# A change to a kernel

A Trainium2 kernel in Tile. Each change is traced through the code before it is run; then its result is given, and at the end why.

## The inputs

From the reference program:

~~~python
D_MODEL = 2048
BATCH = 1
SEQ = 256
DEPTH = 2
GRID_W = 64
CTX_LEN = 256
HEAD_DIM = 128
N_Q_HEADS = 8
N_KV_HEADS = 2
Q_PER_KV = N_Q_HEADS // N_KV_HEADS
ATTN_W = N_Q_HEADS * HEAD_DIM
KV_W = N_KV_HEADS * HEAD_DIM
Q_BLOCK = 128
ATTN_SCALE = HEAD_DIM ** -0.5
ROPE_THETA = 10000.0
AXIS_DIM = HEAD_DIM // 2
N_FREQ = AXIS_DIM // 2
CONV_CH = 1024
CONV_WIDTH = 31
CHUNK = 128
SGU_W = D_MODEL
SGU_GROUPS = 8
SGU_GW = SGU_W // SGU_GROUPS
EV_SPLITS = [KV_W, 2 * KV_W, 2 * KV_W + ATTN_W, 2 * KV_W + 2 * ATTN_W,
             2 * KV_W + 2 * ATTN_W + 2 * CONV_CH]
EV_IN = 2 * KV_W + 2 * ATTN_W + 3 * CONV_CH
EV_MIX = ATTN_W + CONV_CH
OD_IN = 3 * SGU_W
N_EVEN = (DEPTH + 1) // 2
N_ODD = DEPTH // 2
EPS = 1e-6
kernel_name = "hybrid_gqa_conformer_sgu_prefix_block"
_first_inputs = setup_inputs
_narrow_inputs = setup_inputs
~~~

The reference program's inputs, by name, type and shape:

~~~text
x: float32 [1, 256, 2048]
c: float32 [1, 2048]
ctx: float32 [1, 256, 2048]
c_ctx: float32 [2048]
ada_w: float32 [2, 2048, 6144]
ada_b: float32 [2, 6144]
norm_g: float32 [2, 2048]
ev_w_in: float32 [1, 2048, 5632]
ev_q_norm: float32 [1, 128]
ev_k_norm: float32 [1, 128]
ev_dw_w: float32 [1, 31, 1024]
ev_dw_b: float32 [1, 1024]
ev_ln_g: float32 [1, 1024]
ev_ln_b: float32 [1, 1024]
ev_w_out: float32 [1, 2048, 2048]
od_w_in: float32 [1, 2048, 6144]
od_ln_g: float32 [1, 2048]
od_ln_b: float32 [1, 2048]
od_ws: float32 [1, 8, 128, 128]
od_bs: float32 [1, 8, 128]
od_w_out: float32 [1, 2048, 2048]
final_g: float32 [2048]
~~~

## The kernel

This version passes the check below. Parts that the changes do not touch are left out, as marked.

~~~python
# ... lines 1 to 3 stand in the diff
import concourse.tile as tile
from concourse import mybir
from concourse.masks import make_identity
from concourse._compat import with_exitstack
F32 = mybir.dt.float32
F32R = mybir.dt.float32r
AF = mybir.ActivationFunctionType
ALU = mybir.AluOpType
AX = mybir.AxisListType
D = 2048
NKB = 16
T = 256
# ... lines 16 to 21 left out
SMALL = {}
_off = 0
for _n, _w in (
    ("ada_b", 96), ("norm_g", 32), ("dw_w", 8 * CW), ("dw_b", 8), ("ln_g", 8), ("ln_b", 8),
    ("od_ln_g", 16), ("od_ln_b", 16), ("final_g", 16), ("cos", 128), ("sin", 128),
):
# ... lines 28 to 43 stand in the diff
    tc: tile.TileContext,
    xT_d: bass.AP,
    cT_d: bass.AP,
    rows_d: bass.AP,
# ... lines 48 to 54 stand in the diff
    w_uz: bass.AP,
    w_out1: bass.AP,
    wsT_d: bass.AP,
    out_d: bass.AP,
):
# ... lines 60 to 70 stand in the diff
    nc.sync.dma_start(rows, rows_d)
    ccol = con.tile([128, NKB, 32], F32, name="ccol")
    nc.gpsimd.memset(ccol, 0.0)
# ... lines 74 to 79 stand in the diff
        o, tot = SMALL[n]
        return small[:, o + i : o + i + (tot if w is None else w)]
    ident = con.tile([128, 128], F32, name="ident")
    make_identity(nc, ident)
    onesD = con.tile([128, 32], F32, name="onesD")
    nc.vector.memset(onesD, 1.0 / D)
    onesC = con.tile([128, 32], F32, name="onesC")
# ... lines 87 to 89 left out
    epsc = con.tile([128, 1], F32, name="epsc")
    nc.vector.memset(epsc, EPS)
    rowh = con.tile([10, 128], F32R, name="rowh")
    rowl = con.tile([10, 128], F32R, name="rowl")
    nc.vector.tensor_copy(rowh, rows)
# ... lines 95 to 103 stand in the diff
        nc.vector.memset(q4[32 * g : 32 * g + 1, :], 1.0)
    def colsum(p, ones, src, n, tot):
        g = n % 4
        nc.tensor.matmul(p[32 * g : 32 * g + 32, :T], ones, src, start=n < 4, stop=n >= tot - 4, tile_position=(0, 32 * g))
    def colsum_all(p):
        r = tmp.tile([128, T], F32, tag="adar", name="csum", bufs=1)
        nc.scalar.copy(r, p[:, :T])
# ... lines 111 to 116 stand in the diff
    xh = [s8(f"xT{i}") for i in range(2)]
    def load_x():
        for i in range(2):
            nc.sync.dma_start(xh[i], xT_d[:, i * 8 : (i + 1) * 8, :])
    def xb(kb):
        return xh[kb // 8][:, kb % 8, :]
    modv = [con.tile([128, 3, NKB], F32, name=f"modv{i}") for i in range(2)]
    modc = con.tile([128, 2, NKB], F32, name="modc")
    class Job:
# ... lines 126 to 131 stand in the diff
        for u in range(NKB // nk):
            jb = Job()
# ... lines 134 to 141 stand in the diff
                for a in range(nk):
                    kb = u * nk + a
                    for g in range(4):
                        nc.tensor.matmul(st8["p"][32 * g : 32 * g + 32, :w], ccol[:, kb, :],
                                         jb.raw[:, a, g * w : (g + 1) * w], start=kb == 0, stop=kb == NKB - 1,
                                         tile_position=(0, 32 * g))
                if u == NKB // nk - 1:
                    ada_fin(l, c0, cw, st8["p"])
            jb.load, jb.split, jb.mm = load, lambda: None, mm
            js.append(jb)
        return js
    def ada_fin(l, c0, cw, p):
        w = cw // 4
# ... lines 155 to 161 stand in the diff
        for i in range(2 if l == 0 and kind < 2 else 1):
            dst = (modc if i else modv[l])[:, kind, k0 : k0 + 4 * nb].rearrange("p (g b) -> p g b", b=nb)
            src = pt[:, : nb * 128].rearrange("p (b g x) -> p g b x", g=4, x=32)[:, :, :, i]
            ab = sm("ada_b", l * 48 + c0 // 128, 4 * nb).rearrange("p (g b) -> p g b", b=nb)
            nc.vector.tensor_tensor(out=dst, in0=src, in1=ab, op=ALU.add)
# ... lines 167 to 181 stand in the diff
            eng.tensor_tensor(out=jb.lo.rearrange("p a b -> p (a b)"), in0=jb.raw, in1=hv.bitcast(F32),
# ... lines 183 to 209 stand in the diff
        for n, kp in enumerate(kps):
            def mmf(jb, kp=kp, n=n):
                if n == 0:
                    for i in range(len(hs)):
                        accs[i] = bank("acc")
                for i, (h, ch) in enumerate(hs):
                    for kt in range(2):
                        hh, hl = h(kp * 2 + kt)
                        sl = slice(ch * 128, ch * 128 + 128)
                        s0 = n == 0 and kt == 0
                        s1 = n == len(kps) - 1 and kt == 1
                        nc.tensor.matmul(accs[i], hh[:, sl], jb.hi[:, kt, :], start=s0, stop=False)
                        nc.tensor.matmul(accs[i], hh[:, sl], jb.lo[:, kt, :], start=False, stop=False)
                        nc.tensor.matmul(accs[i], hl[:, sl], jb.hi[:, kt, :], start=False, stop=s1)
                if n == len(kps) - 1:
                    for i in range(len(hs)):
                        post(i, accs[i])
            jobs.append(w_job(src_f(kp), 512, mmf))
    def hook(fn):
        jb = Job()
        jb.kind = "H"
        jb.load = jb.split = lambda: None
        jb.mm = fn
        return jb
    def rms_rB(src_half, name):
        pr = bank("rms")
        for i in range(2):
            sq = s8("sq")
            nc.scalar.activation(sq, src_half[i], AF.Square)
            for k in range(8):
                colsum(pr, onesD, sq[:, k, :], i * 8 + k, 16)
        pr = colsum_all(pr)
# ... lines 242 to 267 stand in the diff
        st["rx"] = rms_rB(xh, "rB0")
    def load_ctx():
        st["cx"] = [s8(f"cT{i}") for i in range(2)]
        for i in range(2):
            nc.sync.dma_start(st["cx"][i], cT_d[:, i * 8 : (i + 1) * 8, :])
# ... lines 273 to 291 stand in the diff
            out.append(x)
            want = (i + 1) * len(b) // len(a)
            out.extend(b[n:want])
# ... lines 295 to 338 stand in the diff
            cv[f"p{i // 2}"] = bank("conv")
        p = cv[f"p{i // 2}"]
        for n in range(t0, t1):
            t = TAPS[n]
            w = sm("dw_w", i * CW + t, 1)
# ... lines 344 to 346 left out
            if n == 0:
                nc.vector.tensor_scalar(out=o, in0=y, scalar1=w, scalar2=sm("dw_b", i, 1), op0=ALU.mult, op1=ALU.add)
            else:
                nc.vector.scalar_tensor_tensor(out=o, in0=y, scalar=w, in1=o, op0=ALU.mult, op1=ALU.add)
# ... lines 351 to 389 stand in the diff
            def post_a(a, i=i, da=da):
                part(da, a, g)
            def post_b(a, i=i, da=da, db=db):
                part(db, a, g)
                if last:
                    cv["g"] = gaT
                    nc.scalar.activation(db, db, AF.Sigmoid)
                    nc.vector.tensor_tensor(out=da, in0=da, in1=db, op=ALU.mult)
# ... lines 398 to 407 stand in the diff
    knb = con.tile([128, 128], F32, name="knb")
    pb = bank("knb_p")
    bcast(pb[:, :128], 1)
    nc.scalar.copy(knb, pb[:, :128])
    rtab = {}
    for nm, g in (("q", qnb), ("k", knb)):
        tt = con.tile([128, 2, 4, 64], F32, name=f"rt_{nm}")
        rtab[nm] = tt
        for c in range(2):
            co, si = sm("cos", c * 64, 64), sm("sin", c * 64, 64)
            for n, (gg, cs) in enumerate(((0, co), (1, si), (0, si), (1, co))):
                nc.vector.tensor_tensor(out=tt[:, c, n, :], in0=g[:, gg * 64 : gg * 64 + 64], in1=cs, op=ALU.mult)
    def rope(dst, src, nm, c, nh):
        def tb(n):
            return rtab[nm][:, c, n : n + 1, :].broadcast_to([128, nh, 64])
# ... lines 423 to 435 stand in the diff
            junk = tmp.tile([128, 128], F32, tag="sqj", name="sqj", bufs=1)
            nc.scalar.activation(junk, src[:, h * 128 : (h + 1) * 128], AF.Square, scale=HD ** -0.5,
                                 accum_out=ssq[:, h : h + 1])
        rsqrt(ssq, ssq)
        if mul is not None:
            nc.vector.tensor_scalar(out=ssq, in0=ssq, scalar1=mul, scalar2=None, op0=ALU.mult)
        return ssq
# ... lines 443 to 453 stand in the diff
            rope(kr, s3, "k", i, 2)
        else:
            nc.vector.tensor_tensor(out=kr, in0=s3, in1=knb.unsqueeze(1).broadcast_to([128, 2, 128]), op=ALU.mult)
        pt = bank("ktp")
        for h in range(2):
            nc.tensor.transpose(pt[:, h * 128 : (h + 1) * 128], kr[:, h, :], ident)
        nc.scalar.copy(at["kT"][:, :, i * 128 : (i + 1) * 128], pt[:, :256].rearrange("p (h k) -> p h k", h=2))
    def rope_q(i, cg):
        if "qT" not in at:
            at["qT"] = s8("qT", (NQ, T))
            at["rq"] = {}
        src = q_sb[:, i, cg * 512 : (cg + 1) * 512]
        at["rq"][i, cg] = head_rstd(src, 4, "qss", HD ** -0.5)
        qr = tmp.tile([128, 4, 128], F32, tag="P", name="qr", bufs=3)
        rope(qr, src.rearrange("p (h d) -> p h d", h=4), "q", i, 4)
        pt = bank("qtp")
        for h in range(4):
            nc.tensor.transpose(pt[:, h * 128 : (h + 1) * 128], qr[:, h, :], ident)
        nc.scalar.copy(at["qT"][:, cg * 4 : cg * 4 + 4, i * 128 : (i + 1) * 128],
                       pt.rearrange("p (h k) -> p h k", h=4))
    def attn_head(kvh, c, hq):
        h = kvh * 4 + hq
        S = bank("S")
# ... lines 477 to 482 left out
        nc.scalar.activation(P, S, AF.Exp, bias=mx[:, 1:2], scale=rq, accum_out=mx[:, 2:3])
# ... lines 484 to 486 left out
    def attn_tr(kvh, c, hq):
# ... lines 488 to 491 left out
        for kc in range(4):
            nc.tensor.transpose(pt[:, kc * 128 : (kc + 1) * 128], P[:, kc * 128 : (kc + 1) * 128], ident)
        nc.scalar.copy(at["PT"][:, :, hq, :], pt.rearrange("p (c q) -> p c q", c=4))
    def attn_pv(kvh, c):
        if "mix" not in at:
# ... lines 497 to 507 stand in the diff
        for p in range(2):
            s = slice(p * 4, p * 4 + 4)
            split_act(at["mix"][:, s, :], at["h"][0][:, s, :], at["h"][1][:, s, :])
    def attn_steps():
        out = []
        todo = [(kvh, c, hq) for kvh in range(NKV) for c in range(2) for hq in range(4)]
        for n in range(len(todo) + 2):
            if n < len(todo):
                out.append(lambda n=n: attn_head(*todo[n]))
            if n >= 2:
                out.append(lambda n=n: attn_tr(*todo[n - 2]))
                if n % 4 == 1:
                    out.append(("za", lambda n=n: attn_pv(*todo[n - 2][:2])))
        out.append(("za", attn_fin))
        return out
# ... lines 523 to 525 left out
    def out_part(w, l, h, fin, kbs, last):
        segs = []
        for cg in range(8):
            js = []
            def post(a, cg=cg):
                for b in range(2):
                    kb = 2 * cg + b
                    nc.vector.scalar_tensor_tensor(out=xb(kb), in0=a[:, b * T : (b + 1) * T],
                                                   scalar=modv[l][:, 2, kb : kb + 1], in1=xb(kb), op0=ALU.mult,
# ... lines 535 to 541 stand in the diff
    def rms_acc(key):
        def fin(cg):
            if cg == 0:
                l1[key] = bank("rms1")
# ... lines 546 to 551 stand in the diff
    def rstd_of(key, name):
        rB = tmp.tile([128, T], F32, tag="rB", name=name, bufs=2)
        rsqrt(rB, colsum_all(l1[key])[:, :T])
        return rB
    def prep1():
# ... lines 557 to 562 left out
    def h1(kb):
        a, b = l1["h"][kb // 8]
        return a[:, kb % 8, :], b[:, kb % 8, :]
    def v_part():
        js = []
        for cg in range(4):
            def post(i, a, cg=cg):
                if cg == 0:
                    l1[f"v{i}"] = s8(f"v{i}", (2048,))
                    l1[f"st{i}"] = con.tile([128, 4, 6], F32, name=f"bst{i}")
# ... lines 573 to 585 left out
    def sgu_const():
# ... lines 587 to 591 left out
        for j in range(2):
            pb = bank("bs_p")
# ... lines 594 to 601 left out
    def sgu_mixed(i):
        if i % 4 == 0:
            l1[f"m{i // 4}"] = s8(f"m{i // 4}")
        pm = bank("sgu")
# ... lines 606 to 619 left out
    def u_part():
        js = []
        for i in range(8):
            def post(a, i=i):
                ub = tmp.tile([128, 2, T], F32, tag="sg", name="ub", bufs=3)
                nc.scalar.activation(ub.rearrange("p a b -> p (a b)"), a, AF.Gelu_apprx_tanh)
# ... lines 626 to 632 stand in the diff
        for i in range(8):
            def post(a, i=i):
                if i % 4 == 0:
                    l1[f"mh{i // 4}"] = (s8("m1h", dt=F32R), s8("m1l", dt=F32R))
                zb = tmp.tile([128, 2, T], F32, tag="sg", name="zb", bufs=3)
                nc.scalar.activation(zb.rearrange("p a b -> p (a b)"), a, AF.Silu)
                s = slice((2 * i) % 8, (2 * i) % 8 + 2)
                m = l1[f"m{i // 4}"][:, s, :]
# ... lines 641 to 647 stand in the diff
        return a[:, kb % 8, :], b[:, kb % 8, :]
    def final():
        rB = rstd_of("r2", "rB2")
        for g in range(4):
# ... lines 652 to 660 stand in the diff
        jb.key = key
        return jb
    def drain(key, n=None):
        k = 0
        while side[key] and (n is None or k < n):
            s = side[key].pop(0)
# ... lines 667 to 700 stand in the diff
    deadline, n = {}, 0
    for j in plan:
        if j.kind == "H":
            if hasattr(j, "key"):
# ... lines 705 to 708 left out
    for j in plan:
# ... lines 710 to 716 left out
        while ns < len(work) and ns < p + SA:
            if id(work[ns]) in pos:
                work[ns].split()
            ns += 1
        j.mm()
        if j.kind == "W":
# ... lines 723 to 729 stand in the diff
def _rows4(w):
    k, c = w.shape
    return np.ascontiguousarray(
        w.reshape(k // 512, 4, 128, c // 256, 256).transpose(3, 0, 2, 1, 4).reshape(c // 256, k // 512, 128, 1024))
def _rows2(w):
    k, c = w.shape
    return np.ascontiguousarray(
        w.reshape(k // 256, 2, 128, c // 512, 512).transpose(3, 0, 2, 1, 4).reshape(c // 512, k // 256, 128, 1024))
def _cols(v):
    return np.ascontiguousarray(v.reshape(-1, 128).T)
def _layout(i):
# ... lines 741 to 747 left out
    w_in = a["ev_w_in"][0][:, perm]
# ... lines 749 to 754 left out
    parts = {
# ... lines 756 to 763 left out
    ccol = np.stack([a["c"][0].reshape(NKB, 128).T, a["c_ctx"].reshape(NKB, 128).T], axis=-1)
    def xt(x):
        return np.ascontiguousarray(x.T.reshape(NKB, 128, T).transpose(1, 0, 2))
    od = a["od_w_in"][0]
# ... lines 768 to 775 stand in the diff
        "wsT": np.ascontiguousarray(a["od_ws"][0].transpose(2, 0, 1)),
    }
def kernel(**inputs):
    import concourse.bacc as bacc
    from concourse.bass_utils import run_bass_kernel_spmd
    arrays = _layout(inputs)
    nc = bacc.Bacc("TRN2", target_bir_lowering=False, num_devices=1)
# ... lines 783 to 789 stand in the diff
    return np.ascontiguousarray(np.asarray(o).transpose(1, 0, 2).reshape(D, T).T)[None]
~~~

## The check

Each version is built for the chip and then run in the instruction-level simulator with its race detector on. The run must end, and the outputs must be finite and agree with the reference within bounds. A version can fail by a data race, a semaphore race, a deadlock, NaN or inf, wrong values, a read of memory that it has not written, or a refusal by the build. The simulator fills memory that was never written with NaN and refuses most reads of bytes that still belong to an earlier tile. Tile gives a tile its slot at its first write; tiles of one tag take their slots in the order in which the code first writes them, while other ready work may be reordered; a deadlock over slots is found when the kernel is built. The race detector takes semaphore waits and drains, with what follows from them, as order. Queue order serves between TensorE's matmuls and transposes, except in the row-tile case below; on another engine it does not order a compute instruction's write after an earlier compute instruction's read, whatever the distance. It also counts as data races, when nothing orders them, two engines on one PSUM bank and 32-partition quadrant, reads included; two matmuls from different row tiles of one tiling mode into one bank and quadrant; and two Pool instructions in which different Q7 cores both read or both write the same 16 partitions, the cores being counted from each operand's start partition. A wait on an engine's compute instruction covers its earlier compute instructions. Most reads of SBUF or PSUM bytes last written under another tensor's name are refused, padding included.

## Change 1, to the kernel above

~~~diff
--- before.py
+++ after.py
@@ -1,3 +1,4 @@
+import math
 from contextlib import ExitStack
 import numpy as np
 import concourse.bass as bass
@@ -28,16 +29,27 @@
     SMALL[_n] = (_off, _w)
     _off += _w
 SMALL_W = _off
-RW = 8
+RE = lambda nc: nc.vector
+BANKS = {"acc": "a", "S": "s", "conv": "m", "ada": "m"}
+BUFS = {"a": 4, "s": 1, "m": 3}
+ZG = ()
+P2 = 3
+RW = 7
 LA = 8
 SA = 3
 POOL = 4
-P0 = 66
-P1 = 104
+P0 = 60
+P1 = 116
 NG = 4
-G = 4
-XTRA = 8
-GK = NKB // G
+F0 = 0
+F1 = 16
+PACE = 1.3
+GROUPS = ((0, 2), (2, 2), (4, 4), (8, 4), (12, 4))
+G = len(GROUPS)
+XTRA = (0, 0, 0, 0)
+TSET = ((1, 3072), (1, 4096), (1, 5120))
+NCOLS = [(l, c) for l in range(2) for c in range(0, 6144, 256) if (l, c // 1024 * 1024) not in TSET]
+NOFF = {lc: 256 * n for n, lc in enumerate(NCOLS)}
 @with_exitstack
 def backbone_kernel(
     ctx: ExitStack,
@@ -48,7 +60,10 @@
     ccol_d: bass.AP,
     small_d: bass.AP,
     ada_d: bass.AP,
-    w_kvq: bass.AP,
+    adat_d: bass.AP,
+    crow_d: bass.AP,
+    w_kv: bass.AP,
+    w_q: bass.AP,
     w_gate: bass.AP,
     w_out0: bass.AP,
     w_v: bass.AP,
@@ -60,11 +75,12 @@
     nc = tc.nc
     con = ctx.enter_context(tc.tile_pool(name="con", bufs=1))
     ring = ctx.enter_context(tc.tile_pool(name="ring", bufs=3))
-    big = ctx.enter_context(tc.tile_pool(name="big", bufs=13))
+    big = ctx.enter_context(tc.tile_pool(name="big", bufs=14))
     tmp = ctx.enter_context(tc.tile_pool(name="tmp", bufs=2))
     psum = ctx.enter_context(tc.tile_pool(name="psum", bufs=8, space=bass.MemoryType.PSUM))
     def bank(name):
-        return psum.tile([128, 512], F32, tag="b", name=name)
+        tag = BANKS.get(name, "m")
+        return psum.tile([128, 512], F32, tag=tag, name=name, bufs=BUFS[tag])
     def s8(name, shape=(8, T), dt=F32):
         return big.tile([128] + list(shape), dt, tag="s8", name=name)
     rows = con.tile([10, 128], F32, name="rows")
@@ -74,6 +90,9 @@
     cin = con.tile([128, NKB, 2], F32, name="cin")
     nc.sync.dma_start(cin, ccol_d)
     nc.scalar.activation(ccol[:, :, 0:2], cin, AF.Silu)
+    crow = tmp.tile([4, 512], F32, tag="sg", name="crow", bufs=3)
+    nc.sync.dma_start(crow, crow_d)
+    nc.scalar.activation(crow, crow, AF.Silu)
     small = con.tile([128, SMALL_W], F32, name="small")
     nc.sync.dma_start(small, small_d)
     def sm(n, i=0, w=None):
@@ -95,9 +114,18 @@
     nc.vector.tensor_tensor(out=rowl, in0=rows, in1=rowh.bitcast(F32), op=ALU.subtract)
     sel = con.tile([10, 10], F32R, name="sel")
     nc.vector.tensor_copy(sel, ident[0:10, 0:10])
-    def bcast(dst, n):
-        nc.tensor.matmul(dst, sel[:, n : n + 1].broadcast_to([10, 128]), rowh, start=True, stop=False)
-        nc.tensor.matmul(dst, sel[:, n : n + 1].broadcast_to([10, 128]), rowl, start=False, stop=True)
+    def bcast(dst, n, hi=rowh, lo=rowl, k=10):
+        nc.tensor.matmul(dst, sel[0:k, n : n + 1].broadcast_to([k, 128]), hi, start=True, stop=False)
+        nc.tensor.matmul(dst, sel[0:k, n : n + 1].broadcast_to([k, 128]), lo, start=False, stop=True)
+    cb = s8("cb", (2048,))
+    crh = tmp.tile([4, 512], F32R, tag="sg", name="crh", bufs=3)
+    crl = tmp.tile([4, 512], F32R, tag="sg", name="crl", bufs=3)
+    nc.vector.tensor_copy(crh, crow)
+    nc.vector.tensor_tensor(out=crl, in0=crow, in1=crh.bitcast(F32), op=ALU.subtract)
+    for q in range(4):
+        pb = bank("cb_p")
+        bcast(pb, q, crh, crl, 4)
+        nc.scalar.copy(cb[:, q * 512 : (q + 1) * 512], pb)
     q4 = con.tile([128, 128], F32, name="q4")
     nc.vector.memset(q4, 0.0)
     for g in range(4):
@@ -111,6 +139,9 @@
         o = bank("csum_p")
         nc.tensor.matmul(o[:, :T], q4, r, start=True, stop=True)
         return o
+    wrm = con.tile([128, 1], F32, name="wrm")
+    def warm(func):
+        nc.scalar.activation(wrm, epsc, func)
     def rsqrt(dst, src):
         nc.scalar.activation(dst, src, AF.Sqrt, bias=epsc)
         nc.vector.reciprocal(dst, dst)
@@ -126,6 +157,34 @@
         raw = None
         pool = False
     def ada_jobs(l, c0, cw):
+        return adat_jobs(l, c0) if (l, c0) in TSET else adan_jobs(l, c0, cw)
+    def adat_jobs(l, c0):
+        js = []
+        n = TSET.index((l, c0))
+        res = con.tile([128, 8, 2], F32, name=f"adat{n}")
+        for t in range(8):
+            for q in range(2):
+                jb = Job()
+                jb.kind = "A"
+                def load(jb=jb, t=t, q=q):
+                    jb.raw = ring.tile([128, 1024], F32, tag="raw", name="traw", bufs=RW)
+                    nc.sync.dma_start(jb.raw, adat_d[n, t, q])
+                def mm(jb=jb, t=t, q=q):
+                    nc.vector.scalar_tensor_tensor(
+                        out=jb.raw, in0=jb.raw, scalar=1.0, in1=cb[:, q * 1024 : (q + 1) * 1024], op0=ALU.mult,
+                        op1=ALU.mult, accum_out=res[:, t, q : q + 1])
+                    if t == 7 and q == 1:
+                        kind, k0 = c0 // D, (c0 % D) // 128
+                        dst = modv[l][:, kind, k0 : k0 + 8]
+                        nc.vector.tensor_tensor(out=dst, in0=res[:, :, 0], in1=res[:, :, 1], op=ALU.add)
+                        nc.vector.tensor_tensor(out=dst, in0=dst, in1=sm("ada_b", l * 48 + c0 // 128, 8), op=ALU.add)
+                        if kind == 1:
+                            nc.vector.scalar_tensor_tensor(out=dst, in0=dst, scalar=1.0,
+                                                           in1=sm("norm_g", l * NKB + k0, 8), op0=ALU.add, op1=ALU.mult)
+                jb.load, jb.split, jb.mm = load, lambda: None, mm
+                js.append(jb)
+        return js
+    def adan_jobs(l, c0, cw):
         js = []
         nk, w = 1024 // cw, cw // 4
         st8 = {}
@@ -134,8 +193,9 @@
             jb.kind = "A"
             def load(jb=jb, u=u):
                 jb.raw = ring.tile([128, nk, cw], F32, tag="raw", name="araw", bufs=RW)
+                d0 = NOFF[l, c0 // 256 * 256] + c0 % 256
                 nc.sync.dma_start(
-                    jb.raw, ada_d[l, u * nk * 128 : (u + 1) * nk * 128, c0 : c0 + cw].rearrange("(a p) c -> p a c", p=128))
+                    jb.raw, ada_d[u * nk * 128 : (u + 1) * nk * 128, d0 : d0 + cw].rearrange("(a p) c -> p a c", p=128))
             def mm(jb=jb, u=u):
                 if u == 0:
                     st8["p"] = bank("ada")
@@ -155,7 +215,7 @@
         r = tmp.tile([128, 256], F32, tag="adar", name="adar", bufs=1)
         nc.scalar.copy(r[:, :w], p[:, :w])
         pt = bank("adat")
-        nb = w // 128
+        nb = max(1, w // 128)
         for b in range(nb):
             nc.tensor.transpose(pt[:, b * 128 : (b + 1) * 128], r[:, b * 128 : (b + 1) * 128], ident)
         kind, k0 = c0 // D, (c0 % D) // 128
@@ -167,15 +227,15 @@
             if kind == 1:
                 ng = sm("norm_g", l * NKB + k0, 4 * nb).rearrange("p (g b) -> p g b", b=nb)
                 nc.vector.scalar_tensor_tensor(out=dst, in0=dst, scalar=1.0, in1=ng, op0=ALU.add, op1=ALU.mult)
-    def w_job(src, width, mmf):
+    def w_job(src, width, mmf, tot=1024):
         jb = Job()
         jb.kind = "W"
         def load():
-            jb.raw = ring.tile([128, 1024], F32, tag="raw", name="raw", bufs=RW)
+            jb.raw = ring.tile([128, tot], F32, tag="raw", name="raw", bufs=RW)
             nc.sync.dma_start(jb.raw, src)
         def split():
-            jb.hi = ring.tile([128, 1024 // width, width], F32R, tag="whi", name="whi")
-            jb.lo = ring.tile([128, 1024 // width, width], F32R, tag="wlo", name="wlo")
+            jb.hi = ring.tile([128, tot // width, width], F32R, tag="whi", name="whi")
+            jb.lo = ring.tile([128, tot // width, width], F32R, tag="wlo", name="wlo")
             hv = jb.hi.rearrange("p a b -> p (a b)")
             nc.scalar.activation(hv, jb.raw, AF.Copy)
             eng = nc.gpsimd if jb.pool else nc.vector
@@ -183,27 +243,28 @@
                               op=ALU.subtract)
         jb.load, jb.split, jb.mm = load, split, lambda: mmf(jb)
         return jb
-    def w_rows(jobs, src_f, kbs, h, accs, first, last, post):
-        kqs = sorted({kb // 4 for kb in kbs})
-        for n, kq in enumerate(kqs):
-            def mmf(jb, kq=kq, n=n):
+    def w_rows(jobs, src, kbs, h, post):
+        accs = {}
+        parts = [(kq, [kb % 4 for kb in kbs if kb // 4 == kq]) for kq in sorted({kb // 4 for kb in kbs})]
+        for n, (kq, kts) in enumerate(parts):
+            def mmf(jb, kq=kq, n=n, kts=kts):
                 if n == 0:
                     accs["t"] = bank("acc")
                 a = accs["t"]
-                for kt in range(4):
-                    kb = kq * 4 + kt
-                    hh, hl = h(kb)
+                for kt in kts:
+                    hh, hl = h(kq * 4 + kt)
+                    k = kt - kts[0]
                     for b in range(2):
                         o = a[:, b * T : (b + 1) * T]
-                        wh, wl = jb.hi[:, kt, b * 128 : (b + 1) * 128], jb.lo[:, kt, b * 128 : (b + 1) * 128]
-                        end = n == len(kqs) - 1 and kt == 3
-                        nc.tensor.matmul(o, wh, hh, start=(n == 0 and kt == 0 and b == 0), stop=False,
+                        wh, wl = jb.hi[:, k, b * 128 : (b + 1) * 128], jb.lo[:, k, b * 128 : (b + 1) * 128]
+                        end = n == len(parts) - 1 and kt == kts[-1]
+                        nc.tensor.matmul(o, wh, hh, start=(n == 0 and kt == kts[0] and b == 0), stop=False,
                                          skip_group_check=True)
                         nc.tensor.matmul(o, wh, hl, start=False, stop=False, skip_group_check=True)
                         nc.tensor.matmul(o, wl, hh, start=False, stop=end, skip_group_check=True)
-                if n == len(kqs) - 1:
+                if n == len(parts) - 1:
                     post(a)
-            jobs.append(w_job(src_f(kq), 256, mmf))
+            jobs.append(w_job(src[kq][:, kts[0] * 256 : (kts[-1] + 1) * 256], 256, mmf, len(kts) * 256))
     def w_cols(jobs, src_f, kbs, hs, post):
         kps = sorted({kb // 2 for kb in kbs})
         accs = {}
@@ -242,26 +303,27 @@
         rB = tmp.tile([128, T], F32, tag="rB", name=name, bufs=2)
         rsqrt(rB, pr[:, :T])
         return rB
+    def split_act(src, hi, lo):
+        nc.scalar.activation(hi, src, AF.Copy)
+        nc.vector.tensor_tensor(out=lo, in0=src, in1=hi.bitcast(F32), op=ALU.subtract)
     def make_h(src_f, rB, shift, scale, hh, hl, kbs, m=8):
         for k0 in range(kbs[0], kbs[-1] + 1, 2):
             t = tmp.tile([128, 2, T], F32, tag="ht", name="ht", bufs=3)
             nc.vector.tensor_tensor(out=t, in0=src_f(k0), in1=rB.unsqueeze(1).broadcast_to([128, 2, T]), op=ALU.mult)
             for k in range(2):
                 kb = k0 + k
-                nc.scalar.activation(hh[:, kb % m, :], t[:, k, :], AF.Identity, bias=shift[:, kb : kb + 1],
-                                     scale=scale[:, kb : kb + 1])
-                nc.scalar.activation(t[:, k, :], t[:, k, :], AF.Identity, bias=shift[:, kb : kb + 1],
-                                     scale=scale[:, kb : kb + 1])
+                nc.vector.tensor_scalar(out=t[:, k, :], in0=t[:, k, :], scalar1=scale[:, kb : kb + 1],
+                                        scalar2=shift[:, kb : kb + 1], op0=ALU.mult, op1=ALU.add)
             s = slice(k0 % m, k0 % m + 2)
-            nc.vector.tensor_tensor(out=hl[:, s, :], in0=t, in1=hh[:, s, :].bitcast(F32), op=ALU.subtract)
+            split_act(t, hh[:, s, :], hl[:, s, :])
     side = {"attn": [], "conv": []}
     q_sb = s8("q_sb", (2, 1024))
-    kv_sb = s8("kv_sb", (4, 512))
-    zaT = s8("zaT")
-    zbT = s8("zbT")
+    zT = {}
     gaT = s8("gaT")
     gbT = s8("gbT")
     h0 = {}
+    at = {}
+    cv = {}
     hc = {}
     st = {}
     def stats0():
@@ -273,19 +335,24 @@
     def statsc():
         st["rc"] = rms_rB(st["cx"], "rBc")
     def prep_x(g):
-        h0[g] = s8("h0", (2, GK, T), F32R)
-        make_h(lambda k: xh[k // 8][:, k % 8 : k % 8 + 2, :], st["rx"], modv[0][:, 0], modv[0][:, 1], h0[g][:, 0],
-               h0[g][:, 1], range(g * GK, g * GK + GK), GK)
-    def prep_c(g):
-        hc[g] = s8("hc", (2, GK, T), F32R)
-        make_h(lambda k: st["cx"][k // 8][:, k % 8 : k % 8 + 2, :], st["rc"], modc[:, 0], modc[:, 1], hc[g][:, 0],
-               hc[g][:, 1], range(g * GK, g * GK + GK), GK)
+        k0, n = GROUPS[g]
+        if k0 % 4 == 0:
+            st["h"] = s8("h0", (2, 4, T), F32R)
+        h = st["h"]
+        for kb in range(k0, k0 + n):
+            h0[kb] = (h[:, 0, kb % 4, :], h[:, 1, kb % 4, :])
+        make_h(lambda k: xh[k // 8][:, k % 8 : k % 8 + 2, :], st["rx"], modv[0][:, 0], modv[0][:, 1], h[:, 0], h[:, 1],
+               range(k0, k0 + n), 4)
+    def prep_c(kq):
+        h = s8("hc", (2, 4, T), F32R)
+        for kb in range(kq * 4, kq * 4 + 4):
+            hc[kb] = (h[:, 0, kb % 4, :], h[:, 1, kb % 4, :])
+        make_h(lambda k: st["cx"][k // 8][:, k % 8 : k % 8 + 2, :], st["rc"], modc[:, 0], modc[:, 1], h[:, 0], h[:, 1],
+               range(kq * 4, kq * 4 + 4), 4)
     def hx(kb):
-        a = h0[kb // GK]
-        return a[:, 0, kb % GK, :], a[:, 1, kb % GK, :]
+        return h0[kb]
     def hcx(kb):
-        a = hc[kb // GK]
-        return a[:, 0, kb % GK, :], a[:, 1, kb % GK, :]
+        return hc[kb]
     def weave(a, b):
         out, n = [], 0
         for i, x in enumerate(a):
@@ -295,44 +362,72 @@
             n = want
         return out + b[n:]
     def ada_group(g):
-        return weave(ada_jobs(0, g * GK * 128, GK * 128), ada_jobs(0, D + g * GK * 128, GK * 128))
+        k0, n = GROUPS[g]
+        return weave(adan_jobs(0, k0 * 128, n * 128), adan_jobs(0, D + k0 * 128, n * 128))
     def part(dst, a, g):
         if g == 0:
             nc.scalar.copy(dst, a)
         else:
             nc.vector.tensor_tensor(out=dst, in0=a, in1=dst, op=ALU.add)
-    def kvq_part(g, cgs):
+    def kv_part():
+        js = []
+        accs = {}
+        for kq in range(4):
+            js.append(hook(lambda kq=kq: prep_c(kq)))
+            for cg in range(2):
+                def mmf(jb, cg=cg, kq=kq):
+                    for i, h in enumerate((hx, hcx)):
+                        if kq == 0:
+                            accs[i, cg] = bank("acc")
+                        for k in range(4):
+                            hh, hl = h(kq * 4 + k)
+                            for c in range(2):
+                                o = accs[i, cg][:, c * 256 : (c + 1) * 256]
+                                sl = slice(c * 128, c * 128 + 128)
+                                end = kq == 3 and k == 3
+                                nc.tensor.matmul(o, hh[:, sl], jb.hi[:, k, :], start=kq == 0 and k == 0 and c == 0,
+                                                 stop=False, skip_group_check=True)
+                                nc.tensor.matmul(o, hh[:, sl], jb.lo[:, k, :], start=False, stop=False,
+                                                 skip_group_check=True)
+                                nc.tensor.matmul(o, hl[:, sl], jb.hi[:, k, :], start=False, stop=end,
+                                                 skip_group_check=True)
+                        if kq == 3:
+                            if "kv" not in at:
+                                at["kv"] = s8("kv_sb", (4, 512))
+                            nc.scalar.copy(at["kv"][:, 2 * i : 2 * i + 2, cg * 256 : (cg + 1) * 256],
+                                           accs[i, cg].rearrange("p (a b) -> p a b", a=2))
+                            if cg == 0:
+                                for c in (2 * i, 2 * i + 1):
+                                    side["attn"].append(lambda c=c: rope_k(c))
+                js.append(w_job(w_kv[cg, kq], 256, mmf))
+        return js
+    def q_part(g):
         js = []
         last = g == G - 1
-        for cg in cgs:
+        for cg in range(2):
             def post(i, a, cg=cg):
-                if cg == 0:
-                    part(kv_sb[:, i, :], a, g)
-                    if last:
-                        side["attn"].append(lambda: rope_k(i))
-                else:
-                    part(q_sb[:, i, (cg - 1) * 512 : cg * 512], a, g)
-                    if last:
-                        side["attn"].append(lambda: rope_q(i, cg - 1))
-            hs = [(hx, 0), (hx, 1)] + ([(hcx, 0), (hcx, 1)] if cg == 0 else [])
-            w_cols(js, lambda kp, cg=cg: w_kvq[cg, kp], range(g * GK, g * GK + GK), hs, post)
-            if cg == 2 and last:
-                js.append(hook(lambda: side["attn"].extend(attn_steps())))
+                part(q_sb[:, i, cg * 512 : (cg + 1) * 512], a, g)
+                if last:
+                    side["attn"].append(lambda: rope_q(i, cg))
+            w_cols(js, lambda kp, cg=cg: w_q[cg, kp], range(GROUPS[g][0], sum(GROUPS[g])), [(hx, 0), (hx, 1)], post)
         return js
-    def z_part(g, which):
+    def z_part(which, g=None):
         js = []
-        dst = zaT if which == 0 else zbT
+        kbs = range(16) if g is None else range(GROUPS[g][0], sum(GROUPS[g]))
         for i in range(4):
             cg = (0 if which == 0 else 12) + i
-            accs = {}
             def post(a, i=i):
-                d = dst[:, 2 * i : 2 * i + 2, :].rearrange("p a b -> p (a b)")
-                part(d, a, g)
-                if g == G - 1:
-                    nc.scalar.activation(d, d, AF.Silu)
-            w_rows(js, lambda kq, cg=cg: w_gate[cg, kq], range(g * GK, g * GK + GK), hx, accs, True, True, post)
+                if which not in zT:
+                    zT[which] = s8(f"z{which}T")
+                d = zT[which][:, 2 * i : 2 * i + 2, :].rearrange("p a b -> p (a b)")
+                if g is None:
+                    nc.scalar.activation(d, a, AF.Silu)
+                else:
+                    part(d, a, g)
+                    if g == G - 1:
+                        nc.scalar.activation(d, d, AF.Silu)
+            w_rows(js, w_gate[cg], kbs, hx, post)
         return js
-    cv = {}
     TAPS = [PAD] + [t for t in range(CW) if t != PAD]
     def conv_taps(i, t0, t1):
         if i % 2 == 0 and t0 == 0:
@@ -351,39 +446,38 @@
         if i % 2 == 1 and t1 == CW:
             cv["y"] = cv["g"]
             nc.scalar.copy(cv["y"][:, i - 1 : i + 1, :].rearrange("p a b -> p (a b)"), p)
-    def conv_mean():
+    def conv_stats():
         pm = bank("cmean")
-        for i in range(8):
-            colsum(pm, onesC, cv["y"][:, i, :], i, 8)
+        for b in range(8):
+            colsum(pm, onesC, cv["y"][:, b, :], b, 8)
         pm = colsum_all(pm)
-        nc.vector.tensor_tensor(out=cv["y"], in0=cv["y"],
-                                in1=pm[:, :T].unsqueeze(1).broadcast_to([128, 8, T]), op=ALU.subtract)
-    def conv_var():
-        sq = s8("sq")
-        nc.scalar.activation(sq, cv["y"], AF.Square)
         pv = bank("cvar")
-        for i in range(8):
-            colsum(pv, onesC, sq[:, i, :], i, 8)
-        pv = colsum_all(pv)
+        for p in range(4):
+            y = cv["y"][:, 2 * p : 2 * p + 2, :]
+            nc.vector.tensor_tensor(out=y, in0=y, in1=pm[:, :T].unsqueeze(1).broadcast_to([128, 2, T]),
+                                    op=ALU.subtract)
+            sq = tmp.tile([128, 2, T], F32, tag="sg", name="csq", bufs=3)
+            nc.scalar.activation(sq, y, AF.Square)
+            for b in range(2):
+                colsum(pv, onesC, sq[:, b, :], 2 * p + b, 8)
+        warm(AF.Sqrt)
         cv["r"] = tmp.tile([128, T], F32, tag="rB", name="rBv", bufs=2)
-        rsqrt(cv["r"], pv[:, :T])
+        rsqrt(cv["r"], colsum_all(pv)[:, :T])
+        warm(AF.Silu)
         cv["h"] = (s8("mBh", dt=F32R), s8("mBl", dt=F32R))
     def conv_fin(p):
-        s = slice(p * 4, p * 4 + 4)
+        s = slice(p * 2, p * 2 + 2)
         y = cv["y"][:, s, :]
-        nc.vector.tensor_tensor(out=y, in0=y, in1=cv["r"].unsqueeze(1).broadcast_to([128, 4, T]), op=ALU.mult)
-        for i in range(p * 4, p * 4 + 4):
+        nc.vector.tensor_tensor(out=y, in0=y, in1=cv["r"].unsqueeze(1).broadcast_to([128, 2, T]), op=ALU.mult)
+        for i in range(p * 2, p * 2 + 2):
             nc.scalar.activation(cv["y"][:, i, :], cv["y"][:, i, :], AF.Silu, bias=sm("ln_b", i, 1),
                                  scale=sm("ln_g", i, 1))
-        nc.vector.tensor_tensor(out=y, in0=y, in1=zbT[:, s, :], op=ALU.mult)
+        nc.vector.tensor_tensor(out=y, in0=y, in1=zT[1][:, s, :], op=ALU.mult)
         split_act(y, cv["h"][0][:, s, :], cv["h"][1][:, s, :])
-    def split_act(src, hi, lo):
-        nc.scalar.activation(hi, src, AF.Copy)
-        nc.vector.tensor_tensor(out=lo, in0=src, in1=hi.bitcast(F32), op=ALU.subtract)
     def glu_part(g):
         js = []
         last = g == G - 1
-        kbs = range(g * GK, g * GK + GK)
+        kbs = range(GROUPS[g][0], sum(GROUPS[g]))
         for i in range(4):
             da = gaT[:, 2 * i : 2 * i + 2, :].rearrange("p a b -> p (a b)")
             db = gbT[:, 2 * i : 2 * i + 2, :].rearrange("p a b -> p (a b)")
@@ -398,10 +492,10 @@
                     for b in (2 * i, 2 * i + 1):
                         for t0 in range(0, CW, 4):
                             side["conv"].append(lambda b=b, t0=t0: conv_taps(b, t0, min(CW, t0 + 4)))
-            w_rows(js, lambda kq, i=i: w_gate[4 + i, kq], kbs, hx, {}, True, True, post_a)
-            w_rows(js, lambda kq, i=i: w_gate[8 + i, kq], kbs, hx, {}, True, True, post_b)
+            w_rows(js, w_gate[4 + i], kbs, hx, post_a)
+            w_rows(js, w_gate[8 + i], kbs, hx, post_b)
         return js
-    qnb = con.tile([128, 128], F32, name="qnb")
+    qnb = tmp.tile([128, 128], F32, tag="sqj", name="qnb", bufs=1)
     pb = bank("qnb_p")
     bcast(pb[:, :128], 0)
     nc.scalar.copy(qnb, pb[:, :128])
@@ -423,13 +517,12 @@
         e, o = src[:, :, 0:64], src[:, :, 64:128]
         t1 = tmp.tile([128, nh, 64], F32, tag="rp1", name="rp1", bufs=1)
         t2 = tmp.tile([128, nh, 64], F32, tag="rp2", name="rp2", bufs=1)
-        nc.vector.tensor_tensor(out=t1, in0=e, in1=tb(0), op=ALU.mult)
-        nc.vector.tensor_tensor(out=t2, in0=o, in1=tb(1), op=ALU.mult)
-        nc.vector.tensor_tensor(out=dst[:, :, 0:64], in0=t1, in1=t2, op=ALU.subtract)
-        nc.vector.tensor_tensor(out=t1, in0=e, in1=tb(2), op=ALU.mult)
-        nc.vector.tensor_tensor(out=t2, in0=o, in1=tb(3), op=ALU.mult)
-        nc.vector.tensor_tensor(out=dst[:, :, 64:128], in0=t1, in1=t2, op=ALU.add)
-    at = {}
+        RE(nc).tensor_tensor(out=t1, in0=e, in1=tb(0), op=ALU.mult)
+        RE(nc).tensor_tensor(out=t2, in0=o, in1=tb(1), op=ALU.mult)
+        RE(nc).tensor_tensor(out=dst[:, :, 0:64], in0=t1, in1=t2, op=ALU.subtract)
+        RE(nc).tensor_tensor(out=t1, in0=e, in1=tb(2), op=ALU.mult)
+        RE(nc).tensor_tensor(out=t2, in0=o, in1=tb(3), op=ALU.mult)
+        RE(nc).tensor_tensor(out=dst[:, :, 64:128], in0=t1, in1=t2, op=ALU.add)
     def head_rstd(src, n, name, mul=None):
         ssq = tmp.tile([128, n], F32, tag=name, name=name, bufs=4)
         for h in range(n):
@@ -443,11 +536,11 @@
     def rope_k(i):
         if "kT" not in at:
             at["kT"] = con.tile([128, NKV, 512], F32, name="kT")
-        src = kv_sb[:, i, 0:256]
+        src = at["kv"][:, i, 0:256]
         r = head_rstd(src, 2, "kss")
-        kr = tmp.tile([128, 2, 128], F32, tag="kr", name="kr")
+        kr = tmp.tile([128, 2, 128], F32, tag="kr", name="kr", bufs=1)
         for h in range(2):
-            nc.vector.tensor_scalar(out=kv_sb[:, i, h * 128 : (h + 1) * 128], in0=kv_sb[:, i, h * 128 : (h + 1) * 128],
+            nc.vector.tensor_scalar(out=at["kv"][:, i, h * 128 : (h + 1) * 128], in0=at["kv"][:, i, h * 128 : (h + 1) * 128],
                                     scalar1=r[:, h : h + 1], scalar2=None, op0=ALU.mult)
         s3 = src.rearrange("p (h d) -> p h d", h=2)
         if i < 2:
@@ -497,11 +590,11 @@
             at["mix"] = s8("mixA")
         o = bank("O")
         for kc in range(4):
-            nc.tensor.matmul(o, kv_sb[:, kc, 256 + kvh * 128 : 384 + kvh * 128],
+            nc.tensor.matmul(o, at["kv"][:, kc, 256 + kvh * 128 : 384 + kvh * 128],
                              at["PT"][:, kc, :, :].rearrange("p h q -> p (h q)"), start=kc == 0, stop=kc == 3)
         s = slice(kvh * 4, kvh * 4 + 4)
         t = slice(c * 128, c * 128 + 128)
-        nc.vector.tensor_tensor(out=at["mix"][:, s, t], in0=o.rearrange("p (h q) -> p h q", h=4), in1=zaT[:, s, t],
+        nc.vector.tensor_tensor(out=at["mix"][:, s, t], in0=o.rearrange("p (h q) -> p h q", h=4), in1=zT[0][:, s, t],
                                 op=ALU.mult)
     def attn_fin():
         at["h"] = (s8("mAh", dt=F32R), s8("mAl", dt=F32R))
@@ -535,7 +628,7 @@
                                                    op1=ALU.add)
                 if last:
                     fin(cg)
-            w_rows(js, lambda kq, cg=cg: w[cg, kq], kbs, h, {}, True, True, post)
+            w_rows(js, w[cg], kbs, h, post)
             segs += js
         return segs
     l1 = {}
@@ -546,6 +639,11 @@
             sq = tmp.tile([128, 2, T], F32, tag="sg", name="sq2", bufs=3)
             s = slice((2 * cg) % 8, (2 * cg) % 8 + 2)
             nc.scalar.activation(sq, xh[cg // 4][:, s, :], AF.Square)
+            if key == "r2":
+                for kb in (2 * cg, 2 * cg + 1):
+                    nc.scalar.activation(xb(kb), xb(kb), AF.Copy, scale=sm("final_g", kb, 1))
+            if cg == 6:
+                warm(AF.Sqrt)
             for b in range(2):
                 colsum(l1[key], onesD, sq[:, b, :], 2 * cg + b, 16)
         return fin
@@ -626,7 +724,7 @@
                 sgu_mixed(i)
                 m = l1[f"m{i // 4}"][:, (2 * i) % 8 : (2 * i) % 8 + 2, :]
                 nc.vector.tensor_tensor(out=m, in0=m, in1=ub, op=ALU.mult)
-            w_rows(js, lambda kq, i=i: w_uz[i, kq], range(16), h1, {}, True, True, post)
+            w_rows(js, w_uz[i], range(16), h1, post)
         return js
     def z1_part():
         js = []
@@ -641,7 +739,7 @@
                 nc.vector.tensor_tensor(out=m, in0=m, in1=zb, op=ALU.mult)
                 hi, lo = l1[f"mh{i // 4}"]
                 split_act(m, hi[:, s, :], lo[:, s, :])
-            w_rows(js, lambda kq, i=i: w_uz[8 + i, kq], range(16), h1, {}, True, True, post)
+            w_rows(js, w_uz[8 + i], range(16), h1, post)
         return js
     def hm1(kb):
         a, b = l1[f"mh{kb // 8}"]
@@ -652,9 +750,6 @@
             s = slice((g * 4) % 8, (g * 4) % 8 + 4)
             o = xh[g // 2][:, s, :]
             nc.vector.tensor_tensor(out=o, in0=o, in1=rB.unsqueeze(1).broadcast_to([128, 4, T]), op=ALU.mult)
-            for k in range(4):
-                kb = g * 4 + k
-                nc.scalar.activation(xb(kb), xb(kb), AF.Copy, scale=sm("final_g", kb, 1))
             nc.sync.dma_start(out_d[:, g * 4 : g * 4 + 4, :], o)
     def need(key):
         jb = hook(lambda: drain(key))
@@ -667,34 +762,36 @@
             (s[1] if isinstance(s, tuple) else s)()
             k += 1
     g0 = ada_group(0)
-    n = len(g0) // 2
-    plan = g0[:n] + [hook(load_x), hook(stats0)] + g0[n:] + [hook(load_ctx), hook(lambda: prep_x(0))]
+    plan = [hook(load_x)] + g0 + [hook(stats0), hook(lambda: prep_x(0))]
     gate0 = ada_jobs(0, 2 * D, 1024) + ada_jobs(0, 2 * D + 1024, 1024)
     ada1 = [j for c in range(4) for j in ada_jobs(1, c * 1024, 1024)]
     extra = gate0 + ada1
-    for g in range(G - 1):
-        body = kvq_part(g, (1, 2)) + z_part(g, 0) + z_part(g, 1) + glu_part(g)
-        body += ([hook(statsc)] if g == 0 else []) + [hook(lambda g=g: prep_c(g))] + kvq_part(g, (0,))
-        more, extra = extra[:XTRA], extra[XTRA:]
-        plan += weave(body, ada_group(g + 1) + more) + [hook(lambda g=g: prep_x(g + 1))]
+    for g in range(G):
+        body = q_part(g) + glu_part(g)
+        for w in ZG:
+            body += z_part(w, g)
+        if g < G - 1:
+            more, extra = extra[: XTRA[g]], extra[XTRA[g] :]
+            plan += weave(body, ada_group(g + 1) + more) + [hook(lambda g=g: prep_x(g + 1))]
     za_ready = hook(lambda: st.__setitem__("za", True))
-    conv_tail = hook(lambda: side["conv"].extend([conv_mean, conv_var, lambda: conv_fin(0), lambda: conv_fin(1)]))
+    conv_tail = hook(lambda: side["conv"].extend([conv_stats] + [lambda p=p: conv_fin(p) for p in range(4)]))
     o0a = out_part(w_out0, 0, hm, None, range(8), False)
     o0b = out_part(w_out0, 0, hm, rms_acc("r1"), range(8, 16), True)
-    glu = glu_part(G - 1)
-    kvq = [hook(lambda: prep_c(G - 1))] + kvq_part(G - 1, (0, 1, 2))
-    zs = z_part(G - 1, 0) + [za_ready] + z_part(G - 1, 1) + [conv_tail]
-    body = glu[:NG] + kvq + glu[NG:] + zs + [need("attn")] + o0a + [need("conv")] + o0b
-    plan += weave(body, extra)
-    plan += [hook(prep1), hook(sgu_const)]
+    kv = [hook(load_ctx), hook(statsc)] + kv_part() + [hook(lambda: side["attn"].extend(attn_steps()))]
+    zs = ([] if 0 in ZG else z_part(0)) + [za_ready] + ([] if 1 in ZG else z_part(1)) + [conv_tail]
+    body += kv + zs + [need("attn")] + o0a
+    nb = (len(extra) - F0) * len(body) // (len(body) + len(o0b))
+    plan += weave(body, extra[:nb]) + [need("conv")] + extra[nb : nb + F0] + weave(o0b, extra[nb + F0 :])
     late1 = ada_jobs(1, 2 * D, 1024) + ada_jobs(1, 2 * D + 1024, 1024)
     s1 = out_part(w_out1, 1, hm1, rms_acc("r2"), range(16), True)
+    plan += [hook(prep1), hook(sgu_const)] + late1[:F1]
+    late1 = late1[F1:]
     plan += weave(v_part() + u_part() + z1_part(), late1)
     plan += s1 + [hook(final)]
     nw = 0
     for j in plan:
         if j.kind == "W":
-            j.pool = P0 <= nw < P1 and nw % 4 < POOL
+            j.pool = P0 <= nw < P1 and nw % 4 < P2
             nw += 1
     work = [j for j in plan if j.kind != "H"]
     pos = {id(j): n for n, j in enumerate(work)}
@@ -723,7 +820,7 @@
             for key in ("attn", "conv"):
                 ahead = [n for k, n in deadline.items() if k == key and n > p]
                 left = sum(x.kind == "W" for x in work[p + 1 : ahead[0]]) if ahead else 0
-                for _ in range(-(-len(side[key]) // max(1, left))):
+                for _ in range(math.ceil(PACE * len(side[key]) / max(1, left))):
                     if side[key] and isinstance(side[key][0], tuple) and side[key][0][0] == "za" and "za" not in st:
                         break
                     drain(key, 1)
@@ -768,8 +865,11 @@
     return {
         "xT": xt(a["x"][0]), "cT": xt(a["ctx"][0]), "rows": np.ascontiguousarray(rows),
         "ccol": np.ascontiguousarray(ccol), "small": np.ascontiguousarray(small),
-        "ada": a["ada_w"],
-        "w_kvq": _rows2(w_in[:, :1536]), "w_gate": _rows4(w_in[:, 1536:]), "w_out0": _rows4(a["ev_w_out"][0]),
+        "ada": np.concatenate([a["ada_w"][l][:, c : c + 256] for l, c in NCOLS], axis=1),
+        "adat": np.stack([a["ada_w"][l][:, c : c + 1024].T.reshape(8, 128, 2, 1024).transpose(0, 2, 1, 3)
+                          for l, c in TSET]),
+        "crow": a["c"].reshape(4, 512),
+        "w_kv": _rows4(w_in[:, :512]), "w_q": _rows2(w_in[:, 512:1536]), "w_gate": _rows4(w_in[:, 1536:]), "w_out0": _rows4(a["ev_w_out"][0]),
         "w_v": _rows2(od[:, 2048:4096]),
         "w_uz": _rows4(np.concatenate([od[:, :2048], od[:, 4096:]], axis=1)),
         "w_out1": _rows4(a["od_w_out"][0]),
@@ -783,7 +883,7 @@
     args = [nc.dram_tensor(n, v.shape, mybir.dt.from_np(v.dtype), kind="ExternalInput").ap()
             for n, v in arrays.items()]
     args.append(nc.dram_tensor("out_0_dram", (128, NKB, T), F32, kind="ExternalOutput").ap())
-    with tile.TileContext(nc) as tc:
+    with tile.TileContext(nc, schedule_with_timeline_sim=True) as tc:
         backbone_kernel(tc, *args)
     r = run_bass_kernel_spmd(nc, [arrays], core_ids=[0])
     o = r.results[0]["out_0_dram"]
~~~

### Trace

1. The hunks in order.
- Constants: `GROUPS` of sizes 2, 2, 4, 4, 4 replace four equal groups. `BANKS`/`BUFS` split PSUM 4+1+3. `RW` goes from 8 to 7. `TSET`, `NCOLS`, `NOFF` are new.
- Signature: `adat_d`, `crow_d`, `w_kv`, `w_q`. Pool `big` goes from 13 to 14 slots.
- Setup: `crow`, `crh`, `crl` (tag `sg`), `cb` (tag `s8`), wider `bcast`, `warm`.
- Ada: `adat_jobs` on the Vector engine; `adan_jobs` reads the packed `ada_d`; `ada_fin` takes `nb = max(1, w // 128)`.
- `w_job`/`w_rows`: part-width loads through `tot` and `kts`.
- `make_h`, `prep_x`, `prep_c`, `kv_part`, `q_part`, `z_part`: new tile ownership.
- Conv: `conv_stats`, `conv_fin` in four parts. `qnb` moves to tag `sqj`, `kr` to one buffer.
- `rms_acc` applies `final_g`; `final` drops it. Plan order, `PACE`, host layout and timeline scheduling change.

2. PSUM slots. `BUFS` gives 4+1+3 = 8 banks, all of PSUM. `kv_part` takes `accs[i, cg]` for i, cg in {0,1}: four `a` banks held from kq=0 to kq=3, with no other `acc` writer between. On `m`, during the groups, two `ada` accumulators are open, which leaves one bank for `adat`. In the last body there is one `conv`, one `ada` and one transient. In `o0b` there are `rms1`, one `ada` and one transient, since `need("conv")` comes first. Inside `ada_fin`, `p` is copied out before `pt` is first written. Three suffice.

3. Slots of `s8`. At `statsc`, counting `q_sb` and `gbT` as still held: `cb`, two x halves, four `h0`, `q_sb`, `gaT`, `gbT`, `qT` make 11; two `cT` make 13; one `sq` makes 14, and the second `sq` can follow the first's release. `hc` tile n+1 waits for matmuls of tile n or earlier, which are written earlier in the code. Later there are `cb`, x (2), `gaT`, `h0` (4), `qT`, `kv_sb`, `z0T`, `z1T`, `mixA`: 13, plus a possible `PT`, whose allocation is left out: 14 at most. `mAh`/`mAl` come after the last `attn_pv`, when `qT`, `kv_sb` and `z0T` are free. No cycle is visible.

4. `kv_part` accumulation. `start` holds only at kq=0, k=0, c=0, so it clears the whole bank's bits; c=1's first matmul has `start=False` and finds clear bits. The Trainium skill's PSUM page says a matmul without the flag overwrites where the bit is clear. Columns of c=0 and c=1 are disjoint, so both halves start fresh and accumulate correctly.

5. `w_rows` widths. Group 0: kbs 0,1 give parts (0,[0,1]), source columns 0:512, `tot` 512, `hi` of shape [128,2,256], k = 0,1. Group 1: kts [2,3], columns 512:1024, k = 0,1 again. A full group has `tot` 1024. In `w_cols`, group 0 gives kp 0, group 1 kp 1, group 2 kp 2,3. Indices match.

6. Setup names. `crow` is loaded over [4,512] and passed through Silu before `crh` and `crl` read it. `sel[0:4, q]` selects row q, and all four 512-column pieces of `cb` are copied. Every byte of `cb` precedes its reads. `qnb` feeds `rtab` before any `junk` takes `sqj`.

7. `adat_jobs`: `raw` [128,1024] times a `cb` half, accumulated into `res[:, t, q]`; t runs 0 to 7, q 0 to 1, and all 16 entries are written before the last job's sum. Closed.

8. `adan_jobs` for the first group. `ada_group(0)` takes `k0, n = GROUPS[0]` = (0, 2) and calls `adan_jobs(0, 0, 256)` and `adan_jobs(0, 2048, 256)`. There nk = 1024 // 256 = 4 and w = 256 // 4 = 64; there are four jobs of four kb each. Offset: `NOFF[0, 0]` = 0, and `ada_d` columns 0:256 are in bounds. Matmuls write `p[32g:32g+32, :64]` from `raw[:, a, 64g:64g+64]`. So far each access is legal, and the bank holds 64 valid columns in each row strip.

9. Does `ada_fin` handle w = 64? It makes `r` as [128,256] and runs `nc.scalar.copy(r[:, :w], p[:, :w])`, which writes columns 0:64 only. Then `nb = max(1, w // 128)` = max(1, 0) = 1, and the loop transposes `r[:, 0:128]`. Columns 64:128 of `r` have no writer in this tile.

10. Could an earlier tile have left those bytes written? Tag `adar` has `bufs=1`, shared with `csum`. The plan starts `[hook(load_x)] + g0 + [hook(stats0), ...]`, so both ada sequences of group 0 end before `stats0` first calls `colsum_all`. Setup broadcasts use `sg` and PSUM, not `adar`. Hence at the first `ada_fin` the bytes for columns 64:128 of that slot have never been written. Were an older `csum` there, as for group 1, they would belong to another tile.

11. What follows from the read. The transpose puts column j of `r` on partition j of `pt`, so partitions 64 to 127 come from unwritten memory. `src` takes `pt[:, :128]` over all 128 partitions, and `tensor_tensor` writes it into `modv[0][:, 0, 0:4]`. Four blocks are named though the group has two, so even written bytes would be mapped wrongly: 64 columns per g would count as a block of 128. Group 1 rewrites blocks 2 to 5, but blocks 0 and 1 stay.

12. Does another line repair it? For n = 4, cw = 512, w = 128, nb = 1 and the copy fills 0:128, so groups 2 to 4 are sound. For cw = 1024, w = 256, nb = 2, also sound. Only the two groups of size 2 fail, and both run unconditionally. No `memset` of `r` appears; `ada_fin`'s head and dst lines are printed.

13. Remaining places. `conv_fin` covers p 0 to 3 in pairs, so all eight blocks. `rms_acc` squares x before `final_g` scales it in place, so the norm still sees unscaled x. `late1[:F1]` takes the 16 `adat` jobs of (1, 4096), in order. The SBUF total cannot be formed with lines left out; the growth is one 8 KiB slot less a 4 KiB raw buffer and smaller pieces.

14. Weighing. Wrong mapping and NaN spread are both downstream of the transpose at the first `ada_fin`, which reads columns 64:128 of `r` before anything writes them, on every schedule. That read is met before any output. The forecast is a read of memory never written, with NaN on the way as the nearest alternative name for it.

Verdict before the run: it reads memory that it has not written, or goes out of bounds (chance of passing: 3 in 100).

### Result

The version produced NaN or inf.

~~~text
NonfiniteError: adat_318 has 256 nan elements, 50%
~~~

## Trying a fix

Steps 9 to 11 found the fault. adat_318 is likely `pt`: each `src` has 128 × 4 = 512 elements, and its partitions 64 to 127 give the 256 NaN elements, 50%. Repair needs written columns 64:128 and step 11's two-block mapping, both in `ada_fin`.

~~~diff
--- before.py
+++ after.py
@@ -215,16 +215,21 @@
         r = tmp.tile([128, 256], F32, tag="adar", name="adar", bufs=1)
         nc.scalar.copy(r[:, :w], p[:, :w])
+        if w == 64:
+            nc.scalar.copy(r[:, 64:128], p[:, :64])
         pt = bank("adat")
         nb = max(1, w // 128)
+        m = cw // 128 // nb
         for b in range(nb):
             nc.tensor.transpose(pt[:, b * 128 : (b + 1) * 128], r[:, b * 128 : (b + 1) * 128], ident)
         kind, k0 = c0 // D, (c0 % D) // 128
         for i in range(2 if l == 0 and kind < 2 else 1):
-            dst = (modc if i else modv[l])[:, kind, k0 : k0 + 4 * nb].rearrange("p (g b) -> p g b", b=nb)
-            src = pt[:, : nb * 128].rearrange("p (b g x) -> p g b x", g=4, x=32)[:, :, :, i]
-            ab = sm("ada_b", l * 48 + c0 // 128, 4 * nb).rearrange("p (g b) -> p g b", b=nb)
-            nc.vector.tensor_tensor(out=dst, in0=src, in1=ab, op=ALU.add)
+            dst = (modc if i else modv[l])[:, kind, k0 : k0 + m * nb].rearrange("p (g b) -> p g b", b=nb)
+            src = pt[:, : nb * 128].rearrange("p (b g x) -> p g b x", g=m, x=128 // m)
+            ab = sm("ada_b", l * 48 + c0 // 128, m * nb).rearrange("p (g b) -> p g b", b=nb)
+            for s in range(4 // m):
+                q = slice(s * 32 * m, (s + 1) * 32 * m)
+                nc.vector.tensor_tensor(out=dst[q, :, :], in0=src[q, :, :, 32 * s + i], in1=ab[q, :, :], op=ALU.add)
             if kind == 1:
-                ng = sm("norm_g", l * NKB + k0, 4 * nb).rearrange("p (g b) -> p g b", b=nb)
+                ng = sm("norm_g", l * NKB + k0, m * nb).rearrange("p (g b) -> p g b", b=nb)
                 nc.vector.scalar_tensor_tensor(out=dst, in0=dst, scalar=1.0, in1=ng, op0=ALU.add, op1=ALU.mult)
     def w_job(src, width, mmf, tot=1024):
~~~

Both column halves of `r` hold the 64 sums, so the transpose repeats them on partitions 64 to 127. The lower half takes strips 0 and 2, the upper strips 1 and 3, filling exactly two blocks. For wider jobs m = 4 leaves the old indexing. No tile or bank is added. The risks are half-partition slices of rearranged views and a second fault hidden later, so a pass is likely but not sure. Chance of passing: 77 in 100.

The patched version passed the check.

The run confirms that the patched `ada_fin` builds and agrees with the reference in the simulator; it was not run on a chip. The patch cures the fault and keeps the groups of two blocks, giving up no part of the change. It adds one narrow copy and splits the bias add by partition half. The copy and the new indexing were not tested apart.

## Why change 1 failed

The deciding rules: the code's copy is narrower than its transpose, and the check fills unwritten memory with NaN. Before the change the groups had cw 512 and w 128, so the copy filled the block that was transposed, and the four strips were four whole blocks.

A chip would be harmed (not run): leftover bytes enter the modulation, and 64-column strips are mapped as 128-column blocks whatever those bytes are.

The trace in hindsight. The forecast was right in its cause: the run reported NaN in the tile that the transpose fills, and the read itself was not refused. Steps 8 to 11 decided it. Step 2's list of banks for the last body leaves out `conv_stats`, where the mean's `csum_p` bank and `cvar` are held at once beside one `ada`; no `conv` bank is open there, so the count is still three. Step 3 left open whether `PT` takes an `s8` slot, and step 13 could not form the SBUF total, both for left-out lines; the patched version passing with the same pools settles that the slots and the space suffice for the build and the simulator. The second fault in step 11, four blocks named for a group of two, is gone in the patched version through `m * nb`.

To carry over. When a change shrinks a group size, recompute the derived widths at the smallest group; a `max(1, ...)` that keeps a loop alive can make a transpose read columns that the narrower copy did not write.
